# A change to a kernel

A Trainium2 kernel in Tile. Each change is traced through the code before it is run; then its result is given, and at the end why.

## The reference

~~~python
import jax, jax.numpy as jnp
from jax import lax
import numpy as np
D_MODEL = 1024
BATCH = 1
SEQ = 1024
DEPTH = 2
N_MIXERS = 2
EXPAND = 2
D_INNER = EXPAND * D_MODEL
A_CHUNK = 128
A_GROUPS = 8
A_GROUP_DIM = D_INNER // A_GROUPS
B_HEADDIM = 64
B_HEADS = D_INNER // B_HEADDIM
B_GROUPS = 8
B_HEADS_PER_GROUP = B_HEADS // B_GROUPS
B_STATE = 128
B_CONV = 4
B_CHUNK = 128
B_GN = B_GROUPS * B_STATE
B_CONV_DIM = D_INNER + 2 * B_GN
B_IN_DIM = D_INNER + B_CONV_DIM + B_HEADS
N_A_LAYERS = (DEPTH + 1) // N_MIXERS
N_B_LAYERS = DEPTH // N_MIXERS
NORM_EPS = 1e-6
LN_EPS = 1e-5
kernel_name = "hybrid_sgu_ssd_interleaved"
def rmsnorm(x, w):
    xf = x.astype(jnp.float32)
    y = xf * lax.rsqrt(jnp.mean(xf * xf, axis=-1, keepdims=True) + NORM_EPS)
    return (y * w.astype(jnp.float32)).astype(x.dtype)
def layernorm(x, w, b):
    xf = x.astype(jnp.float32)
    mu = jnp.mean(xf, axis=-1, keepdims=True)
    var = jnp.mean(jnp.square(xf - mu), axis=-1, keepdims=True)
    y = (xf - mu) * lax.rsqrt(var + LN_EPS)
    return (y * w.astype(jnp.float32) + b.astype(jnp.float32)).astype(x.dtype)
def spatial_gating_mixer(h, w_in, ln_w, ln_b, w_s, b_s, w_out):
    bsz, L, _ = h.shape
    z, u, v = jnp.split(h @ w_in, 3, axis=-1)
    v = layernorm(v, ln_w, ln_b)
    nc = L // A_CHUNK
    v = v.reshape(bsz, nc, A_CHUNK, A_GROUPS, A_GROUP_DIM)
    causal = jnp.tril(jnp.ones((A_CHUNK, A_CHUNK), dtype=bool))
    w_causal = jnp.where(causal[None], w_s, jnp.zeros((), w_s.dtype))
    mixed = jnp.einsum('gts,bcsgd->bctgd', w_causal, v) + b_s.T[None, None, :, :, None]
    mixed = mixed.reshape(bsz, L, D_INNER)
    return (u * mixed * jax.nn.silu(z)) @ w_out
def causal_depthwise_conv(x, w, b):
    y = lax.conv_general_dilated(
        x, w[:, None, :].astype(x.dtype), window_strides=(1,), padding=[(B_CONV - 1, 0)],
        dimension_numbers=('NWC', 'WIO', 'NWC'), feature_group_count=x.shape[-1])
    return y + b
def ssd_mixer(h, w_in, conv_w, conv_b, dt_bias, a_log, d_skip, norm_w, w_out):
    bsz, L, _ = h.shape
    G, J, P, N = B_GROUPS, B_HEADS_PER_GROUP, B_HEADDIM, B_STATE
    proj = h @ w_in
    z = proj[..., :D_INNER]
    xbc = proj[..., D_INNER:D_INNER + B_CONV_DIM]
    dt_raw = proj[..., D_INNER + B_CONV_DIM:]
    xbc = jax.nn.silu(causal_depthwise_conv(xbc, conv_w, conv_b))
    nc = L // B_CHUNK
    x = xbc[..., :D_INNER].reshape(bsz, nc, B_CHUNK, G, J, P)
    Bm = xbc[..., D_INNER:D_INNER + B_GN].reshape(bsz, nc, B_CHUNK, G, N)
    Cm = xbc[..., D_INNER + B_GN:].reshape(bsz, nc, B_CHUNK, G, N)
    dt = jax.nn.softplus(dt_raw.astype(jnp.float32) + dt_bias.astype(jnp.float32))
    dt = dt.reshape(bsz, nc, B_CHUNK, G, J)
    A = -jnp.exp(a_log.astype(jnp.float32)).reshape(G, J)
    dA_cs = jnp.cumsum(dt * A, axis=2)
    seg = dA_cs[:, :, :, None] - dA_cs[:, :, None, :]
    causal = jnp.tril(jnp.ones((B_CHUNK, B_CHUNK), dtype=bool))[:, :, None, None]
    decay = jnp.exp(jnp.where(causal, seg, -jnp.inf))
    cb = jnp.einsum('bclgn,bcsgn->bclsg', Cm, Bm)
    w_ls = (cb[..., None].astype(jnp.float32) * decay * dt[:, :, None]).astype(x.dtype)
    y_diag = jnp.einsum('bclsgj,bcsgjp->bclgjp', w_ls, x)
    decay_to_end = jnp.exp(dA_cs[:, :, -1:] - dA_cs)
    states = jnp.einsum('bclgn,bclgj,bclgjp->bcgjpn', Bm, (decay_to_end * dt).astype(x.dtype), x)
    chunk_decay = jnp.exp(dA_cs[:, :, -1])
    def step(carry, inp):
        st, dec = inp
        return carry * dec[..., None, None] + st, carry
    init = jnp.zeros((bsz, G, J, P, N), jnp.float32)
    _, prev = lax.scan(step, init, (jnp.moveaxis(states.astype(jnp.float32), 1, 0),
                                    jnp.moveaxis(chunk_decay, 1, 0)))
    prev = jnp.moveaxis(prev, 0, 1)
    y_off = jnp.einsum('bclgn,bcgjpn,bclgj->bclgjp', Cm.astype(jnp.float32), prev, jnp.exp(dA_cs))
    y = y_diag + y_off.astype(x.dtype) + x * d_skip.reshape(G, J)[..., None].astype(x.dtype)
    y = y.reshape(bsz, L, D_INNER)
    gated = (y * jax.nn.silu(z)).reshape(bsz, L, B_GROUPS, D_INNER // B_GROUPS)
    gated = rmsnorm(gated, norm_w.reshape(B_GROUPS, D_INNER // B_GROUPS)).reshape(bsz, L, D_INNER)
    return gated @ w_out
def setup_inputs(seed: int = 0) -> dict:
    key = jax.random.key(seed)
    ks = jax.random.split(key, 20)
    f32 = jnp.float32
    nA, nB = N_A_LAYERS, N_B_LAYERS
    x = jax.random.normal(ks[0], (BATCH, SEQ, D_MODEL), f32)
    norm_w = 1.0 + 0.02 * jax.random.normal(ks[1], (DEPTH, D_MODEL), f32)
    final_norm_w = 1.0 + 0.02 * jax.random.normal(ks[2], (D_MODEL,), f32)
    a_w_in = jax.random.normal(ks[3], (nA, D_MODEL, 3 * D_INNER), f32) * D_MODEL ** -0.5
    a_ln_w = 1.0 + 0.02 * jax.random.normal(ks[4], (nA, D_INNER), f32)
    a_ln_b = 0.02 * jax.random.normal(ks[5], (nA, D_INNER), f32)
    a_w_s = jax.random.normal(ks[6], (nA, A_GROUPS, A_CHUNK, A_CHUNK), f32) * A_CHUNK ** -0.5
    a_b_s = 1.0 + 0.1 * jax.random.normal(ks[7], (nA, A_GROUPS, A_CHUNK), f32)
    a_w_out = jax.random.normal(ks[8], (nA, D_INNER, D_MODEL), f32) * D_INNER ** -0.5
    b_w_in = jax.random.normal(ks[9], (nB, D_MODEL, B_IN_DIM), f32) * D_MODEL ** -0.5
    b_conv_w = jax.random.normal(ks[10], (nB, B_CONV, B_CONV_DIM), f32) * B_CONV ** -0.5
    b_conv_b = 0.02 * jax.random.normal(ks[11], (nB, B_CONV_DIM), f32)
    dt0 = jnp.exp(jax.random.uniform(ks[12], (nB, B_HEADS), f32, np.log(1e-3), np.log(1e-1)))
    b_dt_bias = dt0 + jnp.log(-jnp.expm1(-dt0))
    b_a_log = jnp.log(jax.random.uniform(ks[13], (nB, B_HEADS), f32, 1.0, 16.0))
    b_d_skip = 1.0 + 0.1 * jax.random.normal(ks[14], (nB, B_HEADS), f32)
    b_norm_w = 1.0 + 0.02 * jax.random.normal(ks[15], (nB, D_INNER), f32)
    b_w_out = jax.random.normal(ks[16], (nB, D_INNER, D_MODEL), f32) * D_INNER ** -0.5
    return {"x": x, "norm_w": norm_w, "final_norm_w": final_norm_w,
            "a_w_in": a_w_in, "a_ln_w": a_ln_w, "a_ln_b": a_ln_b, "a_w_s": a_w_s, "a_b_s": a_b_s,
            "a_w_out": a_w_out,
            "b_w_in": b_w_in, "b_conv_w": b_conv_w, "b_conv_b": b_conv_b, "b_dt_bias": b_dt_bias,
            "b_a_log": b_a_log, "b_d_skip": b_d_skip, "b_norm_w": b_norm_w, "b_w_out": b_w_out}
def reference(x, norm_w, final_norm_w, a_w_in, a_ln_w, a_ln_b, a_w_s, a_b_s, a_w_out,
              b_w_in, b_conv_w, b_conv_b, b_dt_bias, b_a_log, b_d_skip, b_norm_w, b_w_out):
    h = x
    for i in range(DEPTH):
        hn = rmsnorm(h, norm_w[i])
        k = i // N_MIXERS
        if i % N_MIXERS == 0:
            out = spatial_gating_mixer(hn, a_w_in[k], a_ln_w[k], a_ln_b[k], a_w_s[k], a_b_s[k], a_w_out[k])
        else:
            out = ssd_mixer(hn, b_w_in[k], b_conv_w[k], b_conv_b[k], b_dt_bias[k], b_a_log[k],
                            b_d_skip[k], b_norm_w[k], b_w_out[k])
        h = h + out
    return rmsnorm(h, final_norm_w)
_drawn_inputs = setup_inputs
def setup_inputs(seed=0):
    import zlib
    import numpy as np
    out = dict(_drawn_inputs(seed))
    spreads = {}
    factors = {'final_norm_w': 2.783,
     'a_ln_w': 7.191,
     'a_ln_b': 6.761,
     'b_conv_b': 3.19,
     'b_norm_w': 4.342}
    for name, (base, spread) in spreads.items():
        noise = np.random.default_rng([zlib.crc32(name.encode()), seed]).standard_normal(out[name].shape)
        drawn = base * np.exp(spread * noise) if base else spread * noise
        out[name] = __import__('jax').numpy.asarray(drawn.astype(out[name].dtype))
    for name, factor in factors.items():
        out[name] = (out[name] * factor).astype(out[name].dtype)
    return out
~~~

## The kernel

This version passes the check below. Parts that the changes do not touch are left out, as marked.

~~~python
from contextlib import ExitStack, nullcontext
import concourse.bass as bass
import concourse.tile as tile
from concourse import mybir
from concourse.masks import make_identity
from concourse._compat import with_exitstack
F32 = mybir.dt.float32
F32R = mybir.dt.float32r
AF = mybir.ActivationFunctionType
ALU = mybir.AluOpType
PSUM = bass.MemoryType.PSUM
DRAM = bass.MemoryType.DRAM
P = 128
T = 1024
D = 1024
DI = 2048
# ... lines 17 to 19 left out
G = 8
NH = 32
NORM_EPS = 1e-6
# ... lines 23 to 45 left out
):
# ... lines 47 to 50 left out
    b_w_in, b_w_out = b_w_in[0], b_w_out[0]
# ... lines 52 to 55 left out
    ps = [psum.enter_context(tc.tile_pool(name="ps", bufs=1, space=PSUM))]
    dr = ctx.enter_context(tc.tile_pool(name="dr", bufs=1, space=DRAM))
    def s8(shape, name, dt=F32):
        return sb.tile(shape, dt, name=name, tag="s8", bufs=16)
    def q4(shape, name):
        return sb.tile(shape, F32, name=name, tag="q4", bufs=6)
# ... lines 62 to 74 left out
        return ps[0].tile([P, 512], F32, name=name, tag="acc", bufs=6)
    def acc2(name):
        return ps[0].tile([P, 2, 512], F32, name=name, tag="acc2", bufs=2)
    n_sm = [2]
    def sm(name):
        return ps[0].tile([P, 512], F32, name=name, tag="sm", bufs=n_sm[0])
# ... lines 81 to 83 left out
        ps[0] = psum.enter_context(tc.tile_pool(name=name, bufs=1, space=PSUM))
    def split(hi, lo, src, eng=None, sign=1.0):
# ... lines 86 to 89 left out
        return (eng or nc.vector).tensor_tensor(out=lo, in0=src, in1=hi.bitcast(F32), op=ALU.subtract)
    def load_raw(srcs, kt):
        raw = wr([P, kt, sum(s.shape[1] for s in srcs)])
        o = 0
        for s in srcs:
            w = s.shape[1]
            nc.sync.dma_start(out=raw[:, :, o:o + w], in_=s.rearrange("(k p) n -> p k n", p=P))
            o += w
        return raw
    def load_w(srcs, kt):
        raw = load_raw(srcs, kt)
        hi, lo = wh(raw.shape), wl(raw.shape)
        split(hi, lo, raw)
        return hi, lo
    def mm3(o, l, r, start, stop, more=False):
        kw = dict(skip_group_check=more)
        nc.tensor.matmul(out=o, lhsT=l[0], rhs=r[0], start=start, stop=False, **kw)
        nc.tensor.matmul(out=o, lhsT=l[0], rhs=r[1], start=False, stop=False, **kw)
        nc.tensor.matmul(out=o, lhsT=l[1], rhs=r[0], start=False, stop=stop, **kw)
    def rsqrt_a(v, n, rows=P):
        r = tiny([P, 8], "rr")[:rows, :n]
        nc.gpsimd.tensor_tensor(r, v, mhalf[:rows, :n], ALU.pow)
        return r
    def rsqrt_b(dst, v, r, n, rows=P):
# ... lines 114 to 121 left out
    def rsqrt(dst, src, scale, eps, n, rows=P):
# ... lines 123 to 140 left out
        def __init__(self, H, W, token_major, done, eng=nc.vector, cols=256):
            self.H, self.W, self.token_major, self.done, self.eng = H, W, token_major, done, eng
            self.cols, self.units = cols, 2 if token_major else cols // P
            self.b, self.Y, self.acc, self.u, self.wide, self.t2 = {}, {}, {}, {}, False, None
            self.t4 = False
        def load(self, kh, j):
            self.b[kh, j] = load_raw(self.W(kh, j), 4)
        def add(self, dst, kh, j):
            o = 0
            for w in self.W(kh, j):
                n = w.shape[1]
                nc.gpsimd.dma_start(out=dst[:, :, o:o + n], in_=w.rearrange("(k p) n -> p k n", p=P),
                                    accum_op=ALU.add)
                o += n
# ... lines 155 to 184 left out
        def prep(self, n, lo=None):
# ... lines 186 to 202 left out
        def mm(self, n, i, post=True, halves=(0, 1)):
# ... lines 204 to 226 left out
        def post(self, n, i, parts=(0, 1)):
# ... lines 228 to 242 left out
        def run(self, order=(1, 2, 6, 7, 4, 5, 3), behind={}, unit=None, lo=None):
# ... lines 244 to 276 left out
    def head():
        blk = v_block(0)
        V, S, G = nc.vector, nc.scalar, nc.gpsimd
        TTv, TTg = V.tensor_tensor, G.tensor_tensor
        rows, F, TP, ss, rs = {}, {}, {}, {}, {}
# ... lines 282 to 319 left out
        def yhi(n, src, eng=S.copy):
            blk.Y[n] = (wh([P, 4, 256]), wl([P, 4, 256]))
            eng(out=blk.Y[n][0], in_=src)
        def ylo(n, src, eng=TTv):
# ... lines 324 to 333 left out
        def s4(t, eng=TTg):
            eng(out=F[t - 4][:, 1], in0=F[t - 4][:, 1], in1=F[t][:, 1], op=ALU.subtract)
        b = blk.b
        t1, t2 = q4([P, 4, 256], "t1"), q4([P, 4, 256], "t2")
        blk.t1, blk.t2 = t1, t2
# ... lines 339 to 345 left out
        for kh, j in ((0, 0), (1, 0), (0, 1), (1, 1)):
# ... lines 347 to 424 left out
        for kh, j in ((0, 0), (1, 0), (0, 1), (1, 1)):
# ... lines 426 to 454 left out
    bnw = lambda c, th: par[:, (160, 208)[th] + c:(161, 209)[th] + c]
    convb = lambda c: par[:, 176 + c:177 + c]
    for gp in range(G // 2):
# ... lines 458 to 461 left out
        if gp == 1:
            ws = q4([P, G, P], "ws")
            nc.sync.dma_start(out=ws, in_=a_w_s[0].rearrange("g t s -> t g s"))
            nc.gpsimd.affine_select(out=ws, in_=ws, pattern=[[0, G], [-1, P]], compare_op=ALU.is_ge,
                                    fill=0.0, base=0, channel_multiplier=1)
# ... lines 467 to 502 left out
    y_d, tail = [], []
    for g in range(G):
# ... lines 505 to 538 left out
        y_d.append(dr.tile([P, 2, T], F32, name=f"y_d{g}"))
# ... lines 540 to 542 left out
        if g < G - 1:
            blk.run(behind={6: normalize})
            for m in range(2):
                for th in range(2):
                    mix(m, th)
            store()
# ... lines 549 to 558 stand in the diff
            return self.u[{(0, 0): "u1", (0, 1): "u2", (1, 0): "c21", (1, 1): "u3"}[th, nb]]
        def row(self, th, tt, nb):
            return self.half(th, nb)[tt]
        def load_a(self, i, kh, c):
            if c % 2 == 0:
                self.A[i, kh, c // 2] = s8([P, 4, 512], "ya")
            raw = self.a(i, kh, c)
            g = 4 * kh + c
            src = self.src[g][:, :, i * 512:(i + 1) * 512]
# ... lines 568 to 574 stand in the diff
        def load_b(self, kh, nb, q):
            t = self.B[kh, nb, q] = s8([P, 4, 512], "wb")
            nc.sync.dma_start(out=t, in_=self.wv(kh, nb, q))
        def b12_plus(self, kh, q):
            t = self.B[0, 1, q]
            nc.scalar.mul(t, t, -1.0)
            nc.gpsimd.dma_start(out=t, in_=self.wv(kh, kh, q), accum_op=ALU.add)
        def a(self, i, kh, c):
            return self.A[i, kh, c // 2][:, 2 * (c % 2):2 * (c % 2) + 2, :]
        def b(self, kh, nb, c):
            return self.B[kh, nb, c // 2][:, 2 * (c % 2):2 * (c % 2) + 2, :]
        def prep(self, n, c):
            if (n, c) in self.ops:
                return
            self.fetch(n, c)
            A, B = self.a, self.b
# ... lines 591 to 611 stand in the diff
        def add(self, dst, src):
            nc.gpsimd.dma_start(out=dst, in_=src, accum_op=ALU.add)
        def sums(self, n, c):
            A, B = self.a, self.b
            if n == 2:
                self.add(A(0, 0, c), A(1, 1, c))
            elif n == 6:
# ... lines 619 to 643 stand in the diff
            if n == 4:
                t = s8([P, 4, 512], "u")
                self.u["c21"] = [t[:, k, :] for k in range(4)]
                for i in range(4):
# ... lines 648 to 658 stand in the diff
                    hook(n, c)
                X, Y = self.ops.pop((n, c))
                for i in range(4):
# ... lines 662 to 676 stand in the diff
            if c % 2 == 0:
                self.Y3.append((s8([P, 4, 512], "yh", F32R), s8([P, 4, 512], "yl", F32R)))
            s_ = slice(2 * (c % 2), 2 * (c % 2) + 2)
            split(self.Y3[-1][0][:, s_], self.Y3[-1][1][:, s_], self.b(1, 1, c))
        def prep_unit(self, i, eng=None):
            h_, l_ = wh([P, 8, P]), wl([P, 8, P])
            for q in range(2):
                s_ = slice(4 * q, 4 * q + 4)
                split(h_[:, s_], l_[:, s_], self.A[0, 1, q][:, :, i * P:(i + 1) * P], eng)
            self.ops[3, i] = h_, l_
# ... lines 687 to 695 left out
        def post(self, n, i):
# ... lines 697 to 711 left out
            if n in (2, 4, 5, 3):
                th, nb = {2: (0, 0), 4: (1, 0), 5: (1, 1), 3: (0, 1)}[n]
# ... lines 714 to 738 left out
        def rstd_a(self, th, tt):
            ss = self.ss[th, tt]
            nc.vector.scalar_tensor_tensor(ss[:, 2:3], ss[:, 1:2], 1.0 / D, ss[:, 0:1], ALU.mult, ALU.add)
            self.guess[th, tt] = rsqrt_a(ss[:, 2:3], 1)
        def rstd_b(self, th, tt):
            ss = self.ss.pop((th, tt))
            rsqrt_b(ss[:, 3:4], ss[:, 2:3], self.guess.pop((th, tt)), 1)
            return ss[:, 3:4]
# ... lines 747 to 753 stand in the diff
    f01_d = dr.tile([P, 4, 512], F32, name="f01_d")
    def store_h1(th, tt, nb):
        queue = nc.sync if nb else nc.scalar
        queue.dma_start(out=h1_d[th * 4 + tt][:, nb * 512:(nb + 1) * 512], in_=ao.row(th, tt, nb))
# ... lines 758 to 762 left out
        elif n in (2, 6, 4):
# ... lines 764 to 792 left out
    late = []
# ... lines 794 to 796 left out
    def z_block(b):
# ... lines 798 to 811 left out
        def W(kh, j):
# ... lines 813 to 815 left out
    def dt_load():
        raw = wr([P, 8, 32])
# ... lines 818 to 826 left out
        for kh in range(2):
# ... lines 828 to 841 left out
    SPILT, AHEAD = (0, 1, 3, 5), 16
    zb = [z_block(b) for b in range(4)]
    def into_b():
        V, S, Gp = nc.vector, nc.scalar, nc.gpsimd
        TTv, TTg = V.tensor_tensor, Gp.tensor_tensor
        blk = zb[0]
        nrm, F, TP, st = {}, {}, {}, {}
# ... lines 849 to 902 left out
        for n, _ in enumerate(ao.product(5, hook_a)):
# ... lines 904 to 907 left out
        for kh, j in ((0, 0), (1, 0), (0, 1), (1, 1)):
            blk.load(kh, j)
        ao.last_mm(0)
        for tt in (0, 1):
# ... lines 912 to 919 left out
        for tt in range(4):
# ... lines 921 to 954 left out
        blk.eng = V
        blk.fourth()
        blk.eng = None
# ... lines 958 to 961 left out
        for tt in range(4):
# ... lines 963 to 965 left out
        for tt in range(4):
# ... lines 967 to 977 left out
        for tt in range(4):
# ... lines 979 to 986 left out
        for kh, j in ((0, 0), (1, 0), (0, 1), (1, 1)):
            nxt.load(kh, j)
        for tt in range(4):
# ... lines 990 to 1006 left out
    V = nc.vector
    cs_d = dr.tile([8, NH, P], F32, name="cs_d")
    ecs_d = dr.tile([NH, T], F32, name="ecs_d")
    def decays():
# ... lines 1011 to 1053 left out
        last = dtw[:, 3, :]
# ... lines 1055 to 1057 left out
        for i, src in enumerate((dt, dte, cs, last)):
# ... lines 1059 to 1067 left out
        tok_of.update(tok=tok, decb=decb)
# ... lines 1069 to 1073 left out
    def conv_ops(dst, src, ch, halo=None):
# ... lines 1075 to 1083 left out
    def xbc_block(kind, gs):
# ... lines 1085 to 1089 left out
        def W(kh, j):
            return [b_w_in[kh * 512:(kh + 1) * 512, c:c + n] for c, n in cols(j)]
        def out(th, i, j, src, halo=None):
# ... lines 1093 to 1119 left out
    def rest_a21():
        raw = s8([P, 4, 512], "f01")
# ... lines 1122 to 1124 left out
        split(*H2["A21"], raw)
    plain = [g for g in range(G) if g not in SPILT]
    sts = [{} for _ in range(G)]
    queue = []
    def drain(n=1):
        for _ in range(min(n, len(queue))):
# ... lines 1131 to 1147 stand in the diff
                split(*W[i, kh], raw.pop((i, kh)), nc.gpsimd if i else V)
                load(i + 1, kh)
# ... lines 1150 to 1155 stand in the diff
            if queue:
                queue[-1] += ops.pop(0)
            queue.extend(ops)
            if m == 1:
                queue.append([lambda: nc.scalar.activation(sts[g][kind], sts[g][kind], AF.Silu)])
            return len(queue) - n
        for kh in range(2):
            load(0, kh)
        yield
        for kh in range(2):
            prep(0, kh)
            yield
        last = 0
        for i, (g, kind) in enumerate(seq):
            for m in range(2):
                drain(len(queue) - last)
                ab = acc2("ab")
                for kh in range(2):
                    for th in (1, 0):
                        for k in range(4):
# ... lines 1176 to 1178 left out
                            if (kh, th, k) == (1, 0, 3):
                                last = push(g, kind, m, ab)
# ... lines 1181 to 1186 left out
    pj = projections()
    def blocks():
        ORDER, LAST = (1, 2, 6, 7, 5, 4, 3), (1, 2, 6, 5, 7, 3, 4)
# ... lines 1190 to 1194 left out
        seq = [(k, n) for k in range(len(bs)) for n in (ORDER if k < len(bs) - 1 else LAST)]
# ... lines 1196 to 1210 left out
        for at, (k, n) in enumerate(seq[1:], 1):
# ... lines 1212 to 1239 left out
        next(a21, None)
    with tc.manual_schedule():
        into_b()
        blocks()
    next(pj)
    new_psum("ps_b")
# ... lines 1246 to 1264 stand in the diff
    def prefetch(g, th):
        st = sts[g]
        if g in xbc_d:
            t = st["xbc", th] = s8([P, 4, 512], "xbc")
            nc.sync.dma_start(out=t, in_=xbc_d[g][:, th])
        ze = st["ze", th] = s8([P, 4, 512], "ze")
        if g < G - 1:
            nc.sync.dma_start(out=ze[:, 0:2], in_=z_d[g][:, :, th * 512:(th + 1) * 512])
        for f in range(2):
            for pt in range(2):
                h = 4 * g + 2 * pt + f
                nc.sync.dma_start(out=ze[f * 64:(f + 1) * 64, 2 + pt],
                                  in_=ecs_d[h, th * 512:(th + 1) * 512].partition_broadcast(64))
    class Scan:
        def __init__(self, g, eng):
            self.g, self.st, self.eng = g, sts[g], eng
            self.wl, self.tp, self.cw, self.ps, self.state = {}, {}, {}, {}, {}
# ... lines 1282 to 1295 stand in the diff
            src = cs_d[c, 4 * self.g:4 * self.g + 4, :].rearrange("h l -> (h l)")
            nc.sync.dma_start(out=t.rearrange("p h l -> p (h l)"), in_=src.partition_broadcast(P))
        def pe_a(self, c):
            tp = self.tp[c] = sm("tp")
            for i, m in enumerate((0, 1, 2)):
                nc.tensor.transpose(out=tp[:, i * P:(i + 1) * P], in_=self.x(m, c), identity=ident)
            nc.tensor.matmul(out=tp[:, 384:512], lhsT=self.x(2, c), rhs=self.x(3, c), start=True, stop=True)
        def decay(self, c):
            wl = self.wl[c]
            for j in range(4):
                nc.scalar.activation(wl[:, j, :], wl[:, j, :], AF.Relu, scale=-1.0,
                                     bias=tokc(2, c, self.g)[:, j:j + 1])
            nc.scalar.activation(wl, wl, AF.Exp, scale=-1.0)
        def tokens(self, c):
# ... lines 1310 to 1319 left out
        def weights(self, c):
            wl = self.wl[c]
            V.tensor_tensor(out=wl, in0=wl, in1=self.cw[c][:, 640:768].unsqueeze(1).broadcast_to([P, 4, P]),
                            op=ALU.mult)
        def pe_b(self, c, ends=None):
            w, wl = self.cw[c], self.wl.pop(c)
            yy = sm("yy")
# ... lines 1327 to 1343 left out
        def carry(self, c):
            if 0 < c < 7:
                s_ = self.state[c] = k1([P, 256], "state")
                db = tok_of["decb"][:, c * NH + 4 * self.g:c * NH + 4 * self.g + 4]
                self.eng.tensor_tensor(out=s_.rearrange("p (h d) -> p h d", h=4),
                                       in0=self.state[c - 1].rearrange("p (h d) -> p h d", h=4),
                                       in1=db.unsqueeze(2).broadcast_to([P, 4, 64]), op=ALU.mult)
        def update(self, c):
            if c == 0:
                self.state[0] = k1([P, 256], "state")
# ... lines 1354 to 1361 stand in the diff
                                in1=self.st["ze", c // 4][:, 2:4, c % 4 * P:c % 4 * P + P], op=ALU.mult)
            for pt in range(2):
                V.scalar_tensor_tensor(t2[:, pt, :], self.x(pt, c), dsk[:, 2 * self.g + pt:2 * self.g + pt + 1],
                                       yy[:, pt * P:(pt + 1) * P], ALU.mult, ALU.add)
# ... lines 1366 to 1373 stand in the diff
            if self.g < G - 1:
                nc.sync.dma_start(out=gd[self.g][:, :, th * 512:(th + 1) * 512], in_=self.z(4 * th, 4))
        def sum_a(self):
            nc.gpsimd.tensor_tensor(out=self.sq[:, 0, :], in0=self.sq[:, 0, :], in1=self.sq[:, 1, :], op=ALU.add)
        def sum_b(self, pr=None):
            pr = sm("pr") if pr is None else pr
# ... lines 1380 to 1387 left out
        def sum_c(self, th):
            nc.sync.dma_start(out=ss_d[self.g, th * 512:(th + 1) * 512].rearrange("(h t) -> h t", h=2),
                              in_=self.sr[0:65:64])
    def group_rstd(g, t0, n):
# ... lines 1392 to 1442 stand in the diff
                if g not in scan:
                    scan[g] = Scan(g, nc.gpsimd)
                getattr(scan[g], f)(c, *a)
        prefetch(0, 0)
        project(AHEAD // 2 + 1)
# ... lines 1448 to 1451 left out
        drain(1)
        for n in range(2):
            at("decay", n)
        drain(len(queue))
        at("pe_a", 0), at("tokens", 0), at("weights", 0)
        drain(len(queue))
        project(AHEAD)
# ... lines 1459 to 1468 stand in the diff
            if n > 0:
                at("weights", n + 1)
            at("decay", n + 2)
            at("carry", n + 1)
            at("tokens", n + 2)
            at("gate", n)
# ... lines 1475 to 1481 stand in the diff
                elif c % 4 == 1:
                    sc.sum_a()
                elif c % 4 == 3:
                    sc.sum_c(th)
            if g > 0:
                if c == 4:
                    rs[g] = group_rstd(g - 1, 0, T)
# ... lines 1489 to 1607 stand in the diff
        for tt in range(4):
            bo.last_mm(tt)
            if 0 < tt < 3:
                bo.prep_unit(tt + 1)
            if tt:
                bo.post(3, tt - 1)
                bo.rstd_a(0, tt - 1)
            finish_b(1, tt, r1[:, tt:tt + 1])
            if tt:
                finish_b(0, tt - 1, bo.rstd_b(0, tt - 1))
# ... lines 1618 to 1626 stand in the diff
_OUTS = [((1, 1024, 1024), 'float32')]
def kernel(**inputs):
    import numpy as _np
# ... lines 1630 to 1635 left out
    for name in _INS:
        a = _np.ascontiguousarray(inputs[name])
        arrays[f"in_{name}_dram"] = a
        args.append(nc.dram_tensor(f"in_{name}_dram", a.shape, _mybir.dt.from_np(a.dtype), kind="ExternalInput").ap())
    for i, (shape, dtype) in enumerate(_OUTS):
        dt = _mybir.dt.from_np(_np.dtype(dtype))
        args.append(nc.dram_tensor(f"out_{i}_dram", shape, dt, kind="ExternalOutput").ap())
# ... lines 1643 to 1645 left out
    got = tuple(r.results[0][f"out_{i}_dram"] for i in range(len(_OUTS)))
    return got[0]
~~~

## The check

Each version is built for the chip and then run in the instruction-level simulator with its race detector on. The run must end, and the outputs must be finite and agree with the reference within bounds. A version can fail by a data race, a semaphore race, a deadlock, NaN or inf, wrong values, a read of memory that it has not written, or a refusal by the build. The simulator fills memory that was never written with NaN and refuses most reads of bytes that still belong to an earlier tile. Tile gives a tile its slot at its first write; tiles of one tag take their slots in the order in which the code first writes them, while other ready work may be reordered; a deadlock over slots is found when the kernel is built. The race detector takes semaphore waits and drains, with what follows from them, as order. Queue order serves between TensorE's matmuls and transposes, except in the row-tile case below; on another engine it does not order a compute instruction's write after an earlier compute instruction's read, whatever the distance. It also counts as data races, when nothing orders them, two engines on one PSUM bank and 32-partition quadrant, reads included; two matmuls from different row tiles of one tiling mode into one bank and quadrant; and two Pool instructions in which different Q7 cores both read or both write the same 16 partitions, the cores being counted from each operand's start partition. A wait on an engine's compute instruction covers its earlier compute instructions. Most reads of SBUF or PSUM bytes last written under another tensor's name are refused, padding included.

## Change 1, to the kernel above

~~~diff
--- before.py
+++ after.py
@@ -549,10 +549,9 @@
         else:
             blk.run((1, 2, 6, 7, 4, 5), {6: normalize})
     class Out:
-        ORDER = (1, 7, 2, 6, 4, 5, 3)
-        def __init__(self, src, w, scale, res, accs, keep, ran):
+        def __init__(self, src, w, scale, res, accs, keep, order):
             self.src, self.w, self.scale, self.res, self.accs, self.keep = src, w, scale, res, accs, keep
-            self.ran, self.had, self.late = ran, set(), []
+            self.order, self.had, self.late, self.raw = order, set(), [], {}
             self.A, self.B, self.ops, self.acc, self.u, self.ss, self.guess = {}, {}, {}, {}, {}, {}, {}
             self.Y3 = []
         def half(self, th, nb):
@@ -568,7 +567,10 @@
             if self.scale is None:
                 nc.sync.dma_start(out=raw, in_=src)
             else:
-                self.scale(raw, src, g, i)
+                self.raw[i, kh, c] = self.scale(raw, src, g, i)
+        def ready(self, i, kh, c):
+            if (i, kh, c) in self.raw:
+                self.raw.pop((i, kh, c))()
         def wv(self, kh, nb, q):
             r = kh * 1024 + q * 512
             return self.w[r:r + 512, nb * 512:(nb + 1) * 512].rearrange("(k p) n -> p k n", p=P)
@@ -591,21 +593,17 @@
             (i, j), (k, l) = {1: ((0, 0), (0, 0)), 7: ((0, 0), (0, 1)), 2: ((0, 1), (1, 0)),
                               6: ((0, 0), (0, 0)), 4: ((1, 1), (1, 0)), 5: ((1, 0), (0, 1))}[n]
             x, y = A(i, j, c), B(k, l, c)
+            self.ready(i, j, c)
             xh, xl = (sb.tile([P, 2, 512], F32R, name=m, tag="wr", bufs=4) for m in ("xh", "xl"))
             yh, yl = wh([P, 2, 512]), wl([P, 2, 512])
             split(xh, xl, x, sign=-1.0 if n == 6 else 1.0)
             split(yh, yl, y)
             self.ops[n, c] = (xh, xl), (yh, yl)
-            if n == 1:
-                self.add(x, self.src[c][:, :, 512:1024] if self.scale is None else A(1, 0, c))
-                if self.scale is None:
-                    if c % 2:
-                        self.b12_plus(1, c // 2)
-                elif c == 2:
-                    self.b12_plus(1, 0)
+            if n == 1 and self.scale is None:
+                self.add(x, self.src[c][:, :, 512:1024])
+                if c % 2:
+                    self.b12_plus(1, c // 2)
             elif n == 7:
-                if c == 0 and self.scale is not None:
-                    self.b12_plus(1, 1)
                 self.add(B(0, 0, c), y)
             elif n == 2:
                 nc.scalar.mul(y, y, -1.0)
@@ -619,25 +617,19 @@
                 self.add(B(1, 0, c), B(0, 0, c))
                 self.add(A(0, 1, c), A(0, 0, c))
             elif n == 4:
-                if self.scale is not None:
-                    if c % 2 == 0:
-                        self.b12_plus(0, c // 2)
-                    self.add(A(1, 0, c), A(1, 1, c))
-                else:
-                    if c == 1:
-                        self.b12_plus(0, 1)
-                    nc.vector.tensor_tensor(out=A(1, 0, c), in0=A(1, 0, c), in1=A(1, 1, c), op=ALU.add)
+                if c == 1:
+                    self.b12_plus(0, 1)
+                nc.vector.tensor_tensor(out=A(1, 0, c), in0=A(1, 0, c), in1=A(1, 1, c), op=ALU.add)
         def fetch(self, n, c):
-            need = {1: (("a", 0, 0), ("b", 0, 0), ("b", 0, 1)), 11: (("a", 0, 0), ("b", 0, 0)),
-                    2: (("a", 0, 1), ("b", 1, 0)), 22: (("a", 1, 1),), 4: (("b12", 0, 1),),
-                    5: (("b", 1, 1),)}.get(n, ())
-            if n in ((4,) if self.scale is None else (1, 11)):
-                need += ("a", 1, 0),
+            need = {1: (("a", 0, 0), ("b", 0, 0), ("b", 0, 1)), 2: (("a", 0, 1), ("b", 1, 0)), 22: (("a", 1, 1),),
+                    4: (("b12", 0, 1), ("a", 1, 0)), 5: (("b", 1, 1),)}.get(n, ())
             for kind, i, k in need:
-                at = kind, i, k, c if kind == "a" else c // 2
-                if at not in self.had:
-                    self.had.add(at)
-                    (self.load_a if kind == "a" else self.load_b)(*at[1:])
+                self.get(kind, i, k, c)
+        def get(self, kind, i, k, c):
+            at = kind, i, k, c if kind == "a" else c // 2
+            if at not in self.had:
+                self.had.add(at)
+                (self.load_a if kind == "a" else self.load_b)(*at[1:])
         def product(self, n, hook=None):
             if n in (1, 2, 5):
                 self.acc[n] = self.accs(n)
@@ -648,11 +640,12 @@
                     nc.sync.dma_start(out=t[:, i, :], in_=self.res(4 + i, 0))
             o = self.acc[n] = self.acc[{7: 1, 6: 1, 4: 1, 3: 5}.get(n, n)]
             more = n not in (1, 2, 5)
-            seq = [(m, c) for m in self.ORDER[:6] for c in range(4)]
+            seq = [(m, c) for m in self.order[:6] for c in range(4)]
+            now = n != 2 or self.order[1] == 7
             for c in range(4):
                 self.prep(n, c)
                 at = seq.index((n, c)) + 1
-                if at < len(seq) and seq[at][0] in self.ran:
+                if at < len(seq):
                     self.prep(*seq[at])
                 self.flush()
                 if hook is not None:
@@ -662,15 +655,15 @@
                     for k in range(2):
                         mm3(o[i], [m[:, k, i * P:(i + 1) * P] for m in X], [m[:, k, :] for m in Y],
                             not more and c == 0 and k == 0, c == 3 and k == 1, more)
-                    if c == 3 and i:
+                    if c == 3 and i and now:
                         self.post(n, i - 1)
-                    if c == 3 and i == 3:
+                    if c == 3 and i == 3 and now:
                         self.post(n, i)
-                    if n == 2 and i == 0:
+                    if n == (2 if self.order[1] == 7 else 6) and i == 0:
                         self.add(self.row(0, c, 0), self.res(c, 0))
                     if n == 4 and i == 3:
                         self.add(self.row(1, c, 1), self.res(4 + c, 1))
-                    if n == (4 if self.scale is not None else 5) and i == 3:
+                    if n == 5 and i == 3:
                         self.add(self.row(0, c, 1), self.res(c, 1))
                     yield
         def prep_last(self, c):
@@ -747,7 +740,7 @@
     h1_d = [dr.tile([P, D], F32, name=f"h1_d{t}") for t in range(NT)]
     ao = Out(y_d, a_w_out, None, lambda t, nb: xr[t][:, nb * 512:(nb + 1) * 512],
              lambda n: [f("ao") for f in {1: (acc, acc, acc, acc), 2: (acc, acc, sm, sm), 5: (sm, sm, acc, acc)}[n]],
-             True, Out.ORDER)
+             True, (1, 7, 2, 6, 4, 5, 3))
     H2 = {}
     nwb = q4([P, D], "nwb")
     nc.sync.dma_start(out=nwb, in_=norm_w[1, :].partition_broadcast(P))
@@ -1131,17 +1124,17 @@
             for f in queue.pop(0):
                 f()
     def projections():
-        seq = [(g, kind) for g in plain for kind in ("x", "bc")]
+        seq = [(g, kind) for g in plain for kind in ("x", "bc")] + [(G - 1, "z")]
         raw, W = {}, {}
         def cols(g, kind):
-            return ((DI + g * 256, DI + g * 256 + P) if kind == "x"
+            return ((g * 256, g * 256 + P) if kind == "z" else (DI + g * 256, DI + g * 256 + P) if kind == "x"
                     else (2 * DI + g * P, 2 * DI + 1024 + g * P))
         def load(i, kh):
             if i < len(seq):
                 c = cols(*seq[i])
                 r = slice(kh * 512, (kh + 1) * 512)
-                raw[i, kh] = load_raw([b_w_in[r, c[0]:c[0] + 256]] if seq[i][1] == "x" else
-                                      [b_w_in[r, k:k + P] for k in c], 4)
+                raw[i, kh] = load_raw([b_w_in[r, k:k + P] for k in c] if seq[i][1] == "bc" else
+                                      [b_w_in[r, c[0]:c[0] + 256]], 4)
         def prep(i, kh):
             if i < len(seq):
                 W[i, kh] = wh([P, 4, 256]), wl([P, 4, 256])
@@ -1150,6 +1143,10 @@
         def push(g, kind, m, a):
             if m == 0:
                 sts[g][kind] = s8([P, 2, T], kind)
+            if kind == "z":
+                queue.append([lambda: nc.scalar.activation(sts[g][kind][:, m, :], a.rearrange("p a b -> p (a b)"),
+                                                           AF.Silu)])
+                return 1
             ops = conv_ops(sts[g][kind][:, m, :], a.rearrange("p a b -> p (a b)"), (cols(g, kind)[m] - DI) // P)
             n = len(queue)
             ops = [[o] for o in ops]
@@ -1246,19 +1243,6 @@
     def tokc(v, c, g):
         q, j = c // 2, c % 2
         return tok_of["tok"][:, v, j, q * 32 + 4 * g:q * 32 + 4 * g + 4]
-    def z_last(Z):
-        c = (G - 1) * 256
-        W = [load_w([b_w_in[kh * 512:(kh + 1) * 512, c:c + 256]], 4) for kh in range(2)]
-        for th in range(2):
-            az = acc2("az")
-            for kh in range(2):
-                for m in range(2):
-                    for k in range(4):
-                        mm3(az[:, m, :], [w[:, k, m * P:(m + 1) * P] for w in W[kh]],
-                            [h_[:, k, :] for h_ in H2[f"A{2 - th}{kh + 1}"]], kh == 0 and k == 0, kh == 1 and k == 3)
-                    if (kh, m) == (1, 1):
-                        nc.scalar.activation(Z[:, :, th * 512:(th + 1) * 512], az, AF.Silu)
-                    yield
     gd = []
     ss_d = dr.tile([G, T], F32, name="ss_d")
     rs_d = dr.tile([G, T], F32, name="rs_d")
@@ -1282,14 +1266,14 @@
             if g < G - 1:
                 gd.append(dr.tile([P, 2, T], F32, name=f"g_d{g}"))
             else:
-                gd.append(self.st["Z"])
+                gd.append(self.st["x"])
         def x(self, m, c):
             if self.g in xbc_d:
                 return self.st["xbc", c // 4][:, m, c % 4 * P:c % 4 * P + P]
             return self.st["x" if m < 2 else "bc"][:, m % 2, c * P:(c + 1) * P]
         def z(self, c, n=1):
             if self.g == G - 1:
-                return self.st["Z"][:, :, c * P:(c + n) * P]
+                return self.st["x"][:, :, c * P:(c + n) * P]
             return self.st["ze", c // 4][:, 0:2, c % 4 * P:(c % 4 + n) * P]
         def load(self, c):
             t = self.wl[c] = k2([P, 4, P], "wl")
@@ -1354,8 +1338,12 @@
                 V.tensor_copy(out=self.state[0], in_=self.ps[0][1][:, 0:256])
             elif c < 7:
                 V.tensor_tensor(out=self.state[c], in0=self.ps[c][1][:, 0:256], in1=self.state[c], op=ALU.add)
+        def y(self, c):
+            if self.g == G - 1:
+                return self.z(c)
+            return self.cw[c][:, 768:1024].rearrange("p (m l) -> p m l", m=2)
         def out(self, c):
-            yy, t2 = self.ps.pop(c)[0], self.cw[c][:, 768:1024].rearrange("p (m l) -> p m l", m=2)
+            yy, t2 = self.ps.pop(c)[0], self.y(c)
             if c > 0:
                 t1 = k1([P, 2, P], "t1")
                 V.tensor_tensor(out=t1, in0=yy[:, 256:512].rearrange("p (m l) -> p m l", m=2),
@@ -1366,8 +1354,12 @@
             if c > 0:
                 self.eng.tensor_tensor(out=t2, in0=t2, in1=t1, op=ALU.add)
         def gate(self, c):
-            t2 = self.cw.pop(c)[:, 768:1024].rearrange("p (m l) -> p m l", m=2)
-            return self.eng.tensor_tensor(out=self.z(c), in0=self.z(c), in1=t2, op=ALU.mult)
+            if self.g < G - 1:
+                self.eng.tensor_tensor(out=self.z(c), in0=self.z(c), in1=self.y(c), op=ALU.mult)
+            self.cw.pop(c)
+        def gate_half(self, th):
+            y = self.z(4 * th, 4)
+            V.tensor_tensor(out=y, in0=y, in1=self.st["z"][:, :, th * 512:(th + 1) * 512], op=ALU.mult)
         def squares(self, th):
             sq = self.sq = q4([P, 2, 512], "gsq")
             nc.scalar.activation(sq, self.z(4 * th, 4), AF.Square)
@@ -1392,51 +1384,130 @@
         c = n // P
         sv = tiny([P, 8], "sv")[:, 0:c]
         nc.sync.dma_start(out=sv, in_=ss_d[g, t0:t0 + n].rearrange("(p c) -> p c", c=c))
-        behind = lambda i: nullcontext() if i is None else tc.issue_after(i.ins)
         got = []
-        def guess(after=None):
-            with behind(after):
-                nc.vector.tensor_scalar(sv, sv, 1.0 / 256, NORM_EPS, ALU.mult, ALU.add)
-                got.append(rsqrt_a(sv, c))
-        def tail(after=None, queue=nc.gpsimd):
+        def guess():
+            nc.vector.tensor_scalar(sv, sv, 1.0 / 256, NORM_EPS, ALU.mult, ALU.add)
+            got.append(rsqrt_a(sv, c))
+        def tail():
             rv = tiny([P, 8], "rvv")[:, 0:c]
-            with behind(after):
-                rsqrt_b(rv, sv, got[0], c)
-            queue.dma_start(out=rs_d[g, t0:t0 + n].rearrange("(p c) -> p c", c=c), in_=rv)
+            rsqrt_b(rv, sv, got[0], c)
+            nc.sync.dma_start(out=rs_d[g, t0:t0 + n].rearrange("(p c) -> p c", c=c), in_=rv)
         return guess, tail
-    def last_steps():
-        sc = Scan(G - 1, V)
-        def a(c):
-            sc.load(c), sc.pe_a(c), sc.decay(c), sc.tokens(c), sc.weights(c)
-        a(0)
-        yield
-        for c in range(8):
-            if c < 7:
-                a(c + 1)
-                yield
-            sc.pe_b(c), sc.carry(c), sc.update(c), sc.out(c)
-            last = sc.gate(c)
-            if c == 1:
-                prefetch(G - 1, 1)
-                rs = group_rstd(G - 2, 0, T)
-            if c in (2, 3):
-                rs[c - 2](last)
-            if c % 4 == 3:
-                sc.squares(c // 4), sc.sum_b(), sc.sum_c(c // 4)
+    rbs = {}
+    def weights(g, th):
+        if (g, th) not in rbs:
+            n = min(2 - g % 2, G - 1 - g) or 1
+            t = q4([P, 2, 512], "rb")
+            nc.sync.dma_start(out=t[:, 0:n], in_=rs_d[g:g + n, th * 512:(th + 1) * 512].partition_broadcast(P))
+            for k in range(n):
+                rbs[g + k, th] = t[:, k]
+        return rbs[g, th]
+    def gscale(raw, src, g, th):
+        rb = weights(g, th)
+        if g < G - 1:
+            nc.sync.dma_start(out=raw, in_=src)
+            src = raw
+        def scale():
+            for m in range(2):
+                V.scalar_tensor_tensor(raw[:, m, :], src[:, m, :], bnw(2 * g + m, th), rb, ALU.mult, ALU.mult)
+        return scale
+    outr = out.rearrange("(c p) d -> c p d", p=P)
+    def accs_b(n):
+        if n == 1:
+            return [t[:, i, :] for t in [acc2("bo") for _ in range(2)] for i in range(2)]
+        return [sm("bo") for _ in range(4)]
+    bo = Out(gd, b_w_out, gscale, lambda t, nb: h1_d[t][:, nb * 512:(nb + 1) * 512], accs_b, False,
+             (1, 2, 7, 6, 4, 5, 3))
+    end = {}
+    def hook_b(n, c):
+        last, get = end["scan"], bo.get
+        at = n, c
+        if at == (1, 0):
+            for k in (2, 3):
+                get("a", 0, 0, k)
+            get("b", 0, 0, 2)
+            for k in (0, 1):
+                get("a", 0, 1, k)
+            get("b", 1, 0, 0), get("a", 0, 1, 2), get("b", 1, 0, 2)
+        elif at == (1, 1):
+            last.sum_b(), last.sum_c(0), last.squares(1)
+        elif at == (1, 2):
+            last.sum_b(), last.sum_c(1)
+            end["half"] = [group_rstd(G - 1, 0, 512)]
+            for k in (0, 1):
+                get("a", 1, 0, k)
+            get("b", 0, 1, 0)
+        elif at == (1, 3):
+            end["half"][0][0]()
+            end["half"].append(group_rstd(G - 1, 512, 512))
+        elif n == 2:
+            if c < 2:
+                end["half"][c][1]()
+            if c == 0:
+                end["half"][1][0]()
+                for k in (2, 3):
+                    get("a", 1, 0, k)
+                get("b", 0, 1, 2)
+            elif c == 1:
+                get("a", 0, 1, 3)
+            elif c == 2:
+                get("a", 1, 1, 0), get("a", 1, 1, 1)
+            if c % 2 == 0:
+                bo.b12_plus(1, c // 2)
+            bo.ready(1, 0, c)
+            bo.add(bo.a(0, 0, c), bo.a(1, 0, c))
+        elif n == 7:
+            if c == 0:
+                get("a", 1, 1, 2), get("a", 1, 1, 3)
+            bo.ready(1, 1, c)
+            bo.sums(2, c)
+        elif n == 6:
+            bo.sums(6, c)
+            if c % 2 == 0:
+                get("b12", 0, 1, c)
+            if c == 0:
+                end["fnwb"] = q4([P, D], "fnwb")
+                nc.sync.dma_start(out=end["fnwb"], in_=final_norm_w.partition_broadcast(P))
+            elif c == 3:
+                bo.b12_plus(0, 0)
+        elif n == 4:
+            bo.sums(4, c)
+            bo.post(2, c)
+            if c % 2:
+                get("b", 1, 1, c - 1)
+        elif n == 5:
+            bo.prep_last(c)
+            if c < 2:
+                weigh_left(c)
             if c == 3:
-                half = group_rstd(G - 1, 0, 512)
-            if c in (4, 5):
-                half[c - 4](last)
-            yield
+                bo.prep_unit(0)
+    def finish_b(th, tt, rs):
+        l, r = bo.row(th, tt, 0), bo.row(th, tt, 1)
+        nc.scalar.activation(l, l, AF.Identity, scale=rs)
+        nc.sync.dma_start(out=outr[th * 4 + tt][:, 0:512], in_=l)
+        nc.vector.scalar_tensor_tensor(r, r, rs, end["fnwb"][:, 512:], ALU.mult, ALU.mult)
+        nc.sync.dma_start(out=outr[th * 4 + tt][:, 512:], in_=r)
+    def weigh_left(th):
+        for tt in range(4):
+            r = bo.row(th, tt, 0)
+            nc.vector.tensor_tensor(out=r, in0=r, in1=end["fnwb"][:, 0:512], op=ALU.mult)
     def scans():
-        chunks = [(g, c) for g in range(G - 1) for c in range(8)]
-        N = len(chunks)
+        chunks = [(g, c) for g in range(G) for c in range(8)]
+        N, M = len(chunks), 50
         scan, rs, ran = {}, {}, [0]
         total = 32 * len(plain)
+        def fill():
+            yield from pj
+            yield from bo.product(1, hook_b)
+        fl = fill()
         def project(upto):
             while ran[0] < upto:
-                next(pj, None)
+                next(fl, None)
                 ran[0] += 1
+        def want(at):
+            if at < M:
+                return AHEAD + (total - AHEAD) * at // M
+            return total + 20 * (at - M) // (N - M)
         def at(f, n, *a):
             if 0 <= n < N:
                 g, c = chunks[n]
@@ -1459,10 +1530,18 @@
         at("pe_a", 1), at("tokens", 1), at("weights", 1)
         at("load", 2)
         for n, (g, c) in enumerate(chunks):
-            want = lambda f: AHEAD + (total - AHEAD) * (n + f) // N
+            if n == M + 3:
+                drain(len(queue))
+            elif n == N - 6:
+                end["scan"] = scan[G - 1]
+                for k in range(2):
+                    bo.get("a", 0, 0, k)
+                bo.get("b", 0, 0, 0)
+            elif n == N - 4:
+                bo.prep(1, 0)
             p = g if c >= 4 else g - 1
-            at("pe_b", n, scan[p] if c % 4 == 3 and p >= 0 else None)
-            project(want(.5))
+            at("pe_b", n, scan[p] if c % 4 == 3 and 0 <= p < G - 1 else None)
+            project(want(n + .5))
             at("pe_a", n + 2)
             at("update", n)
             at("out", n)
@@ -1475,7 +1554,7 @@
             drain()
             at("load", n + 3)
             th = 0 if c >= 4 else 1
-            if p >= 0:
+            if 0 <= p < G - 1:
                 sc = scan[p]
                 if c % 4 == 0:
                     sc.squares(th)
@@ -1489,119 +1568,20 @@
                 elif c == 6:
                     rs[g][0]()
                 elif c == 7:
-                    rs[g][1](None, nc.sync)
+                    rs[g][1]()
             if c == 0:
                 prefetch(g, 1)
-            if c == 4:
+            if c == 4 and g < G - 1:
                 prefetch(g + 1, 0)
-            project(want(1))
-        project(total)
-        sc = scan[G - 2]
+            project(want(n + 1))
         drain(len(queue))
-        sc.squares(1), sc.sum_a(), sc.sum_b(), sc.sum_c(1)
-    def interleave(a, na, b, nb):
-        ia = 0
-        for i in range(nb):
-            next(b, None)
-            while ia * nb < (i + 1) * na:
-                next(a, None)
-                ia += 1
-        for _ in b:
+        sc = scan[G - 1]
+        sc.gate_half(0), sc.gate_half(1), sc.squares(0)
+        for _ in fl:
             pass
-        for _ in a:
-            pass
-    with tc.manual_schedule():
-        scans()
-    rbs = {}
-    def weights(g, th):
-        if (g, th) not in rbs:
-            n = min(2 - g % 2, G - 1 - g) or 1
-            t = q4([P, 2, 512], "rb")
-            nc.sync.dma_start(out=t[:, 0:n], in_=rs_d[g:g + n, th * 512:(th + 1) * 512].partition_broadcast(P))
-            for k in range(n):
-                rbs[g + k, th] = t[:, k]
-        return rbs[g, th]
-    def gscale(raw, src, g, th):
-        rb = weights(g, th)
-        if g < G - 1:
-            nc.sync.dma_start(out=raw, in_=src)
-            src = raw
-        for m in range(2):
-            V.scalar_tensor_tensor(raw[:, m, :], src[:, m, :], bnw(2 * g + m, th), rb, ALU.mult, ALU.mult)
-    outr = out.rearrange("(c p) d -> c p d", p=P)
-    def accs_b(n):
-        if n == 1:
-            return [t[:, i, :] for t in [acc2("bo") for _ in range(2)] for i in range(2)]
-        return [sm("bo") for _ in range(4)]
-    bo = Out(gd, b_w_out, gscale, lambda t, nb: h1_d[t][:, nb * 512:(nb + 1) * 512], accs_b, False, (1, 7, 2))
-    def finish_b(th, tt, rs):
-        l, r = bo.row(th, tt, 0), bo.row(th, tt, 1)
-        nc.scalar.activation(l, l, AF.Identity, scale=rs)
-        nc.sync.dma_start(out=outr[th * 4 + tt][:, 0:512], in_=l)
-        nc.vector.scalar_tensor_tensor(r, r, rs, fnwb[:, 512:], ALU.mult, ALU.mult)
-        nc.sync.dma_start(out=outr[th * 4 + tt][:, 512:], in_=r)
-    def weigh_left(th):
-        for tt in range(4):
-            r = bo.row(th, tt, 0)
-            last = nc.vector.tensor_tensor(out=r, in0=r, in1=fnwb[:, 0:512], op=ALU.mult)
-        return last
-    def bo_first():
-        yield from bo.product(1)
-        for n, _ in enumerate(bo.product(7)):
-            if n in (4, 8, 12):
-                bo.fetch(2, n // 4 - 1)
-            yield
-    NZ = 3
-    prev = sts[G - 1]
-    prev["Z"] = s8([P, 2, T], "Z")
-    zl = z_last(prev["Z"])
-    last_ssd = last_steps()
-    for _ in range(NZ):
-        next(zl)
-    for c in range(2):
-        bo.fetch(11, c)
-    for _ in range(8 - NZ):
-        next(last_ssd)
-        next(zl)
-    for _ in zl:
-        pass
-    interleave(last_ssd, 9 + NZ, bo_first(), 32)
     def into_end():
-        rs7 = []
-        def hook(n, c):
-            if (n, c) == (2, 0):
-                bo.fetch(2, 2)
-                rs7.extend(group_rstd(G - 1, 512, 512))
-                rs7[0]()
-                bo.fetch(22, 0)
-            elif (n, c) == (2, 1):
-                bo.fetch(2, 3)
-                rs7[1](None, nc.scalar)
-                bo.fetch(22, 1)
-                bo.sums(2, 0)
-            elif (n, c) == (2, 2):
-                bo.fetch(22, 2)
-                bo.sums(2, 1)
-            elif (n, c) == (2, 3):
-                bo.fetch(22, 3)
-                bo.sums(2, 2)
-            elif n in (6, 4):
-                if (n, c) == (6, 0):
-                    bo.sums(2, 3)
-                if c % 2:
-                    bo.fetch({6: 4, 4: 5}[n], c - 1)
-                bo.sums(n, c)
-                if (n, c) == (6, 2):
-                    weigh_left(0)
-            elif n == 5:
-                bo.prep_last(c)
-                if c == 1:
-                    weigh_left(1)
-                if c == 3:
-                    bo.prep_unit(0)
-        bo.ran = Out.ORDER
-        for n in (2, 6, 4, 5):
-            for _ in bo.product(n, hook):
+        for n in (2, 7, 6, 4, 5):
+            for _ in bo.product(n, hook_b):
                 pass
         bo.prep_unit(1)
         r1 = bo.rstd_half(1)
@@ -1618,9 +1598,8 @@
         bo.post(3, 3)
         bo.rstd_a(0, 3)
         finish_b(0, 3, bo.rstd_b(0, 3))
-    fnwb = q4([P, D], "fnwb")
-    nc.sync.dma_start(out=fnwb, in_=final_norm_w.partition_broadcast(P))
     with tc.manual_schedule():
+        scans()
         into_end()
 _INS = ['x', 'norm_w', 'final_norm_w', 'a_w_in', 'a_ln_w', 'a_ln_b', 'a_w_s', 'a_b_s', 'a_w_out', 'b_w_in',
         'b_conv_w', 'b_conv_b', 'b_dt_bias', 'b_a_log', 'b_d_skip', 'b_norm_w', 'b_w_out']
~~~

### Trace

1. Hunks in order.
- `Out.__init__`: takes `order`, adds `self.raw`.
- `load_a`: keeps the closure from `self.scale`; `ready` runs it later.
- `prep`: calls `self.ready`. For the scaled object, operand sums move from `prep` to hooks.
- `fetch` is split into `fetch` and `get`.
- `product`: always preps the next step; post and residual adds depend on `order`.
- `ao`: order given explicitly.
- `projections`: a ninth item `(7, "z")` writes a new s8 tile `z` from `acc2`; `z_last` is removed.
- `Scan`: for g = 7 the gated value lives in `st["x"]`; `y`, `gate_half` are new.
- `group_rstd`: `issue_after` is removed; the `rs_d` store goes on the sync queue.
- `weights`, `gscale`, `accs_b`, `bo`, `finish_b`, `weigh_left` move before `scans`; `hook_b` is new.
- `scans`: 64 chunks, `M = 50`, `fill()` chains `pj` and `bo.product(1, hook_b)`.
- Tail: `into_end` runs orders 2, 7, 6, 4, 5, then 3.

2. Does `ao` keep its behaviour? With order `(1, 7, 2, 6, 4, 5, 3)`, `now` is true for every n and the first residual test picks n == 2. Its scale is None, so `self.raw` stays empty and `ready` does nothing. `("a", 1, 0)` is fetched at n == 4 as before. This closes.

3. Is `z` legal and written? `cols(7, "z")` gives 1792 and 1920, inside the z columns. `load_raw` takes 256 columns. `push` allocates `sts[7]["z"]` at m == 0, and each queued activation writes one `[P, 1024]` half from an `acc2` view in PSUM on ScalarE. ScalarE may read PSUM. `gate_half` reads both halves after `drain(len(queue))`. It closes.

4. Does the in-place reuse of `st["x"]` lose data? For chunk c, `out` reads `self.x(pt, c)` and writes `t2[:, pt, :]`, which is the same `st["x"][:, pt, c*128:(c+1)*128]` when g = 7. It is an elementwise in-place operation at equal addresses. The transposes of x for chunk c are issued in `pe_a`, two chunks earlier. Later chunks own other columns, and Tile tracks the write after those reads. `gate` for g = 7 only pops `cw`, and `gate_half` multiplies later. This closes.

5. Are the projections of group 7 ready for its chunks? `want(50)` is 128, and the passing code also stops at `project(total)` = 128 before its final drain, so all eight older items are pushed by 128 calls. At n = 53 the queue is drained; the first `pe_a` of chunk 56 is at n = 54. This closes.

6. When does `bo.product(1)` start? The yield lines in `projections` are left out. The passing code needs the eight old items complete in 128 calls, so an item takes 16. The ninth brings about 144, and at most 146 if the two printed prep yields all remain. The first call past that enters `product(1)`, performs its preps and calls `hook_b(1, 0)` before the first matmul. Hence the hook is reached on call 145, or 147 at the latest.

7. Which chunk makes that call? `want(at)` past 50 is `128 + 20*(at-50)//14`.
- n = 58: `want(59)` = 128 + 12 = 140.
- n = 60: `want(61)` = 128 + 15 = 143.
- n = 61: `want(61.5)` = 144, `want(62)` = 145.
- n = 63: `want(63.5)` = 128 + 270//14 = 147, `want(64)` = 148.

The 20 extra calls match sixteen for z and four for the first step of product 1. So `hook_b(1, 0)` is traced at the end of n = 61, and under the largest count in the first `project` of n = 63. `end["scan"]` was set at n = 58 and `prep(1, 0)` ran at n = 60, so those names exist.

8. What does `hook_b(1, 0)` load? It runs `get("a", 0, 0, 2)` and 3, then `get("a", 0, 1, 0)` and 1, then `get("a", 0, 1, 2)`. In `load_a`, `g = 4 * kh + c`: the last call gives g = 6, i = 0. `self.scale(raw, src, 6, 0)` calls `weights(6, 0)` at once; only the multiply is deferred. There n = min(2 - 0, 7 - 6) = 1, and the DMA reads `rs_d[6:7, 0:512]`.

9. Who has written the earlier rows? `rs_d[g-1]` is stored by the `tail` of `group_rstd(g - 1, 0, T)`, called at c == 7 of group g. Rows 0 and 1 were stored at n = 15 and 23, before the reads at n = 58. Rows 2 and 3 were stored at n = 31 and 39, rows 4 and 5 at n = 47 and 55. These close.

10. Who writes row 6 before step 8's read? Only `rs[7][1]()`, at g = 7, c = 7, n = 63. Within that chunk it stands after `project(want(n + .5))`, which has already reached 147. Its guess is at n = 62 (`c == 6`), still no store. So on either count the DMA of `rs_d[6, 0:512]` is traced before any store to that row. Tile derives dependencies from the traced order, so it makes the later store wait for the read and cannot make the read wait for the store. The removed code built `weights` and all of `bo` after `scans()` had traced every chunk, and `fetch(2, 2)` for g = 6 came later still.

11. Does the deferral in `ready` help? It postpones the multiply only. `rb = weights(g, th)` stands outside `scale()`, and `rbs[6, 0]` caches the tile, so the bad row is never reloaded for th = 0. The scaled A(0, 1, 2) then feeds product 2.

12. Other places, briefly. The `acc2` slots for `bo` follow both z tiles; the second z activation is drained at n = 61 before product 1's third output needs the slot. Row 7 is read from `get("a", 0, 1, 3)` at (2, 1), after `end["half"][0][1]()` at (2, 0) stored its first half. The `a(1, 1, 3)` load at (7, 0) follows the second half's tail at (2, 1). Those orders are correct, which leaves row 6.

13. Weighing: the read of `rs_d` row 6 ahead of its only store is fixed by the traced order and holds on every schedule. No race is expected there, since the later store is ordered behind the read. The forecast is a refused read of DRAM bytes never written; if the fill were let through, it would show as NaN. The remaining uncertainty is the left-out yield lines, though a smaller count only makes the read earlier.

Verdict before the run: it reads memory that it has not written, or goes out of bounds (chance of passing: 17 in 100).

### Result

The version produced NaN or inf.

~~~text
NonfiniteError: rs_d_8156 has 65536 nan elements, 100%
~~~

## Trying a fix

Step 10 found it. The 65536 nan elements of rs_d_8156 are 128 partitions times 512 columns: the one-row broadcast of weights(6, 0). The repair must trace get("a", 0, 1, 2) after rs[7][1](); hook (1, 1), which already relies on squares(0) after the chunk loop, supplies that.

~~~diff
--- before.py
+++ after.py
@@ -1429,7 +1429,8 @@
             for k in (0, 1):
                 get("a", 0, 1, k)
-            get("b", 1, 0, 0), get("a", 0, 1, 2), get("b", 1, 0, 2)
+            get("b", 1, 0, 0), get("b", 1, 0, 2)
         elif at == (1, 1):
             last.sum_b(), last.sum_c(0), last.squares(1)
+            get("a", 0, 1, 2)
         elif at == (1, 2):
             last.sum_b(), last.sum_c(1)
~~~

Hook (1, 1) comes four yields after hook (1, 0), so on call 149 or later, past the 148 calls of the scan loop, and row 6 is stored by then. Its operand is first needed by prep(2, 2). The s8 tile now follows both B(1, 0) tiles, and the q4 tile follows both squares tiles. No reader moves ahead of them, so a slot deadlock is unlikely. A second fault in the new tail, hidden by this one, remains the main risk. Chance of passing: 77 in 100.

The patched version passed the check.

The run confirms that row 6 is now stored before its load, and the patch cures the fault; the version was not run on a chip. It gives up the earlier issue of one load. The forecast's "on call 149 or later" rests on left-out yields; the place of `squares(0)` after the loop is printed. No other place to mend shows, and the relocated line was tested together with the whole change.

## Why change 1 failed

The deciding rule comes from the code and Tile's dependency tracking: a load traced before its store is never made to wait for it. Before the change, `last_steps` traced the store of row 6 at c == 3, and `bo_first` traced the load later, at `bo.fetch(2, 2)` during product 7, for `n == 12`; the call in `into_end` only repeated it. A chip would be harmed too, since the load takes whatever `rs_d` held. Not run there.

The trace in hindsight. The forecast named the right cause but the wrong form. Steps 8 and 10 decided it. Step 13 missed the form in "a refused read of DRAM bytes never written": the check reported NaN in `rs_d_8156`, the form it kept only as its fallback. Step 10 is also false where it says that the removed code built `bo` after `scans()` "had traced every chunk": it had traced only groups 0 to 6, and `last_steps`, partly interleaved with `bo_first`, traced group 7. The verdict does not rest on this. Steps 5, 6 and 7 rested on left-out yields, and step 12's `acc2` remark on the same count. The pass of the patched version bears out that the hook at (1, 1) falls after the store, and settles for the check the open doubts over slots, in-place `st["x"]` and row 7. The run showed no second fault.

To carry over. When loads are hoisted into a hook interleaved with their producer, find the call count at which the hook fires and compare it with the trace position of each DRAM row's store. A deferred closure protects only what stands inside it: here the load in `weights` stood outside `scale()`.
